# A change to a kernel

A Trainium2 kernel in Tile for eight cores. Each change is traced through the code before it is run; then its result is given, and at the end why.

## The inputs

From the reference program:

~~~python
D_MODEL = 2048
BATCH = 1
SEQ = 256
DEPTH = 1
CHUNK = 64
EPS = 1e-6
HALF_STEP = 0.5
D_FF = 5632
CONV_DIM = 1024
CONV_WIDTH = 31
RET_HEADS = 4
RET_QK_DIM = 256
RET_V_DIM = 512
RET_QK = RET_HEADS * RET_QK_DIM
RET_V = RET_HEADS * RET_V_DIM
ROPE_BASE = 10000.0
N_MOD_LAYER = 9
IN_COLS = 2 * CONV_DIM + 2 * RET_QK + 2 * RET_V + 2 * D_MODEL
kernel_name = "chunk_causal_conv_retention_hybrid"
_drawn_inputs = setup_float32
def setup_float32(seed: int = 0) -> dict:
    key = jax.random.key(0)
    ks = iter(jax.random.split(key, 32))
    L, D = DEPTH, D_MODEL
    def w(shape, fan_in):
        return jax.random.normal(next(ks), shape, jnp.float32) * (fan_in ** -0.5)
    def gain(shape):
        return 1.0 + 0.05 * jax.random.normal(next(ks), shape, jnp.float32)
    def bias(shape):
        return 0.02 * jax.random.normal(next(ks), shape, jnp.float32)
    return {
        "x": jax.random.normal(next(ks), (BATCH, SEQ, D), jnp.float32),
        "c": jax.random.normal(next(ks), (BATCH, D), jnp.float32),
        "ada_w": w((L, D, N_MOD_LAYER * D), D),
        "ada_b": bias((L, N_MOD_LAYER * D)),
        "ffn1_norm": gain((L, D)),
        "ffn1_w1": w((L, D, D_FF), D),
        "ffn1_w3": w((L, D, D_FF), D),
        "ffn1_w2": w((L, D_FF, D), D_FF),
        "mix_norm": gain((L, D)),
        "w_in": w((L, D, IN_COLS), D),
        "conv_dw_w": w((L, CONV_WIDTH, CONV_DIM), CONV_WIDTH),
        "conv_dw_b": bias((L, CONV_DIM)),
        "conv_ln_g": gain((L, CONV_DIM)),
        "conv_ln_b": bias((L, CONV_DIM)),
        "conv_pw_w": w((L, CONV_DIM, D), CONV_DIM),
        "ret_gn_g": gain((L, RET_V)),
        "ret_gn_b": bias((L, RET_V)),
        "ret_w_o": w((L, RET_V, D), RET_V),
        "w_out": w((L, D, D), D),
        "ffn2_norm": gain((L, D)),
        "ffn2_w1": w((L, D, D_FF), D),
        "ffn2_w3": w((L, D, D_FF), D),
        "ffn2_w2": w((L, D_FF, D), D_FF),
        "final_norm": gain((D,)),
        "ada_f_w": w((D, 2 * D), D),
        "ada_f_b": bias((2 * D,)),
    }
def setup_float32(seed=0):
    import zlib
    import numpy as np
    out = dict(_drawn_inputs(seed))
    spreads = {}
    factors = {'ffn1_norm': 2.854,
     'conv_dw_b': 8.0,
     'conv_ln_g': 5.811,
     'conv_ln_b': 34.281,
     'ret_gn_g': 4.753,
     'ret_gn_b': 30.437,
     'ffn2_norm': 3.407}
    for name, (base, spread) in spreads.items():
        noise = np.random.default_rng([zlib.crc32(name.encode()), seed]).standard_normal(out[name].shape)
        drawn = base * np.exp(spread * noise) if base else spread * noise
        out[name] = jnp.asarray(drawn.astype(out[name].dtype))
    for name, factor in factors.items():
        out[name] = (out[name] * factor).astype(out[name].dtype)
    return out
def setup_inputs():
    return {k: jnp.asarray(v).astype(jnp.bfloat16) for k, v in setup_float32(0).items()}
~~~

## The kernel

This version passes the check below. Parts that the changes do not touch are left out, as marked.

~~~python
import contextlib
import ml_dtypes
import numpy as np
import concourse.bass as bass
import concourse.tile as tile
from concourse import mybir
AF = mybir.ActivationFunctionType
OP = mybir.AluOpType
BF = mybir.dt.bfloat16
F32 = mybir.dt.float32
F16 = mybir.dt.float16
RG = [list(range(8))]
AX8 = ("core_a", "core_b", "hbm")
D = 2048
FF = 704
EPS = 1e-6
FLIGHT = 730 * 1024
KORD = [0, 2, 4, 6, 8, 10, 12, 14, 1, 3, 5, 7, 9, 11, 13, 15]
SMALL = 2.3
BIG = 3.3
def input_shard_spec():
    return {
        "x": (None, None, AX8),
        "ffn1_norm": (None, AX8),
        "mix_norm": (None, AX8),
        "ffn2_norm": (None, AX8),
        "final_norm": (AX8,),
        "ffn1_w1": (None, None, AX8),
        "ffn1_w3": (None, None, AX8),
# ... lines 30 to 36 stand in the diff
        "conv_ln_b": (None, AX8),
        "conv_pw_w": (None, None, AX8),
# ... lines 39 to 45 stand in the diff
    inv = 10000.0 ** (-np.arange(0, 256, 2, dtype=np.float64) / 256)
    ang = inv[:, None] * pos[None, :]
    rot = np.concatenate([np.cos(ang), np.sin(ang)], axis=1).astype(np.float32)
# ... lines 49 to 60 left out
class Order:
# ... lines 62 to 65 left out
    def spawn(self, gen):
        self.n += 1
        self.side.append((self.t, self.n, gen))
        self.run()
# ... lines 70 to 79 left out
    def pe(self, cost):
        self.t += cost
        self.run()
    def wait(self, events, key):
        while key not in events:
            self.t = max(self.t, min(e[0] for e in self.side))
            self.run()
def kernel(tc: tile.TileContext, ins: dict, outs: list) -> None:
# ... lines 88 to 93 left out
    V, S, G, T = nc.vector, nc.scalar, nc.gpsimd, nc.tensor
# ... lines 95 to 101 left out
    ):
# ... lines 103 to 107 left out
        def big(name):
            return pmm.tile([128, 512], F32, name=name, tag="mm")
        def small(name, shape=(128, 128), dt=F32):
            t = psm.tile([128, 2048 // mybir.dt.size(dt)], dt, name=name, tag="sm")
            n = 1
            for d in shape[1:]:
                n *= d
            v = t[:, 0:n]
            return v.rearrange("p (a b) -> p a b", a=shape[1]) if len(shape) == 3 else v
        def mm(out, lhsT, rhs, start, stop):
            T.matmul(out, lhsT, rhs, start=start, stop=stop, skip_group_check=True)
        chain = []
        def wload(out, in_):
# ... lines 121 to 144 left out
        def ktiles(ap2, k0, n, step=1):
            return ap2.rearrange("(k p) w -> p k w", p=128)[:, k0 : k0 + (n - 1) * step + 1 : step, :]
        def load_ada(j, name):
            t = wp.tile([128, 16, 256], BF, name=name, tag="ada", bufs=2)
            if j < 9:
                src = ins["ada_w"][0][:, bass.ds(spid * 256 + j * D, 256)]
            else:
                src = ins["ada_f_w"][:, bass.ds(spid * 256 + (j - 9) * D, 256)]
            for k in range(0, 16, 4):
                wload(t[:, k : k + 4, :], ktiles(src, k, 4))
            return t
        def load_ffn13(pre):
            ts = []
            for q in range(4):
                t = wp.tile([128, 4, 2 * FF + 64], BF, name=f"{pre}w13_{q}", tag="wf", bufs=8)
                for k in range(0, 4, 2):
                    k0 = KORD[4 * q + k]
                    wload(t[:, k : k + 2, 0:FF], ktiles(ins[pre + "w1"][0], k0, 2, 2))
                    wload(t[:, k : k + 2, FF + 64 : 2 * FF + 64], ktiles(ins[pre + "w3"][0], k0, 2, 2))
                ts.append(t)
            return ts
        def load_ffn2(pre):
            ts = []
# ... lines 168 to 180 stand in the diff
        rows1 = cp.tile([20, 128], BF, name="rows1")
        eye_f = cp.tile([128, 128], F32, name="eye_f")
        eye_b = cp.tile([128, 128], BF, name="eye_b")
        xin = cp.tile([128, 2, 256], BF, name="xin")
        S.dma_start(out=eye_b[:], in_=eye_d[:])
        S.dma_start(out=xin[:], in_=ins["x"][0].rearrange("(h p) f -> p h f", p=128))
        S.dma_start(out=rowsc[:], in_=ins["c"][0].rearrange("(k p) -> k p", p=128))
        S.dma_start(
            out=rows1[0:18, :],
# ... lines 190 to 197 stand in the diff
        aw_sc2 = load_ada(4, "aw_sc2")
        rot = cp.tile([128, 512], F16, name="rot")
        mask = cp.tile([128, 2, 128], F16, name="mask")
        sel = cp.tile([128, 2, 8], F32, name="sel")
        wi = [wp.tile([128, 4, 1536], BF, name=f"wi{q}", tag="wf", bufs=8) for q in range(4)]
# ... lines 203 to 205 left out
        aw_sh2 = load_ada(3, "aw_sh2")
# ... lines 207 to 210 left out
        wload(mask[:], mask_d[bass.ds(spid * 128, 128), :].rearrange("p (b c) -> p b c", b=2))
        wload(sel[:], sel_d[bass.ds(spid * 128, 128), :].rearrange("p (b c) -> p b c", b=2))
        for g in range(4):
            load_cols(512 + g * 256, spid * 256 + 4096 + g * 2048, 256)
# ... lines 215 to 232 stand in the diff
        rows2 = cp.tile([48, 128], BF, name="rows2")
        vecs = [
            ("mix_norm", ins["mix_norm"][0], 2),
            ("ffn2_norm", ins["ffn2_norm"][0], 2),
            ("final_norm", ins["final_norm"][:], 2),
# ... lines 238 to 243 left out
        col = {}
        at = 0
        for nm, src, n in vecs:
# ... lines 247 to 250 left out
        G.dma_start(out=rows2[at : at + 31, :], in_=ins["conv_dw_w"][0])
# ... lines 252 to 257 left out
        sch = Order()
        done = {}
# ... lines 260 to 263 left out
        def matvec(aw, bias, name):
            ps = small(name + "_ps", (128, 2))
            for t in range(2):
                for k in range(16):
                    mm(ps[:, t : t + 1], aw[:, k, t * 128 : (t + 1) * 128], cact[:, k : k + 1], k == 0, k == 15)
            m = cp.tile([128, 2], F32, name=name)
            V.tensor_tensor(m[:], ps, bias, OP.add)
            sch.t += 0.8
            return m
        def adab(j):
            return vt1[:, 2 * j : 2 * j + 2]
# ... lines 275 to 278 left out
        def half(g, name):
# ... lines 280 to 282 left out
        pool_last, pool_sends = [], []
# ... lines 284 to 290 left out
        def pool_step(ins):
            if pool_last:
                behind(ins, pool_last[-1])
            pool_last.append(ins)
        def sent(lead):
            ready, _, send, _ = nc.cur_bb.bb.instructions[-4:]
            if len(pool_sends) >= lead:
# ... lines 298 to 311 stand in the diff
            sent(3)
        def pow_rstd(ms, name, n=1):
            r = ap.tile([128, 2], F32, name=name, tag="rstd", bufs=4)
            i = G.tensor_tensor(r[:, 0:n], ms, nhalf[:, 0:n], OP.pow)
            pool_step(i.ins)
            return r
        def bcast(out_ps, vec):
            mm(out_ps, vec.to_broadcast([128, 128]), eye_f[:], True, True)
# ... lines 320 to 325 stand in the diff
        for h in range(2):
            ps = small(f"xtp{h}", (128, 2, 128), BF)
            for f in range(2):
                T.transpose(ps[:, f, :], xin[:, h, f * 128 : (f + 1) * 128], eye_b[:])
            V.tensor_copy(xT[h][:], ps)
            sq = f256(f"sq1{h}")
            S.activation(sq[:], xT[h][:], AF.Square)
            sq1.append(sq)
        ps = small("vtc", (128, 16), BF)
        T.transpose(ps, rowsc[:], eye_b[0:16, 0:16])
        cact = cp.tile([128, 16], BF, name="cact")
        S.activation(cact[:], ps, AF.Silu)
        ps = small("ss1", (128, 2))
        for h in range(2):
            for f in range(2):
                mm(ps[:, h : h + 1], sq1[h][:, f, :], ones_f[:], f == 0, f == 1)
# ... lines 342 to 368 stand in the diff
        vt2 = cp.tile([128, 48], F32, name="vt2s")
        dwd = cp.tile([128, 31, 128], BF, name="dwd")
        def prep_vt2():
            ps = small("vt2", (128, 48), BF)
            T.transpose(ps, rows2[:], eye_b[0:48, 0:48])
            V.tensor_copy(vt2[:], ps)
            for w in range(31):
# ... lines 376 to 413 stand in the diff
            bc = small(f"bc_{tag}")
            bcast(bc, r[:, 0:1])
            xn = f256(f"xn_{tag}")
            V.tensor_tensor(xn[:], xs[:], bc.unsqueeze(1).to_broadcast([128, 2, 128]), OP.mult)
            ho = ap.tile([128, 2, 128], BF, name=f"ho_{tag}", tag="ho", bufs=2)
# ... lines 419 to 436 stand in the diff
                        emit(ps[:, q * 128 : (q + 1) * 128], 2 * (4 * b + q) + f)
                        if q < 3:
                            sch.pe(cost / 4)
                    dst = send[:, 4 * b : 4 * b + 4, :]
                    src = ps[:].rearrange("p (a t) -> p a t", a=4)
                    if b == 0:
                        S.copy(dst, src)
                    else:
# ... lines 445 to 456 stand in the diff
            base = 640 if i == 10 else (i % 2) * (FF + 64) + (i // 2) * 128
            return w[n // 4][:, n % 4, base : base + 128]
        def copy_tail(t, k):
            S.copy(t[:, k : k + 2, FF : FF + 64], t[:, k : k + 2, 2 * FF : 2 * FF + 64])
        def ffn_act(u1, u3, dst, p, tag):
            s = ap.tile([128, 256], BF, name=f"s_{tag}", tag="sil", bufs=3)
            sz = 1
            for d in u1.shape[1:]:
                sz *= d
            sv = s[0:p, 0:sz]
            if len(u1.shape) == 3:
                sv = sv.rearrange("p (a b) -> p a b", a=u1.shape[1])
# ... lines 469 to 491 stand in the diff
                ps = big(f"up{tag}_{b}")
# ... lines 493 to 508 stand in the diff
                    for q in range(4):
                        j = 2 * (4 * (b % 2) + q) + b // 2
# ... lines 511 to 533 stand in the diff
                m = matvec(aw, bias, name)
                if gain == "half":
                    m = half(m, name + "h")
                elif gain is not None:
# ... lines 538 to 560 stand in the diff
            ps = small(f"s2_{tag}", (128, 2))
            for q, src in enumerate((data, sq)):
                for f in range(nt):
                    mm(ps[:, q : q + 1], src[:, f, :], ones_f[:], f == 0, f == nt - 1)
            sch.t += 0.3 * nt
# ... lines 566 to 572 stand in the diff
                sm = ap.tile([128, 2, 8], F32, name=f"s2m_{tag}", tag="s2m", bufs=2)
                V.tensor_tensor(sm[:], sa[:].rearrange("p r q -> p q r"), sel[:], OP.mult)
                V.tensor_reduce(tot[:], sm[:], mybir.AxisListType.X, OP.add)
            else:
                V.tensor_reduce(tot[:], sa[:].rearrange("p r q -> p q r"), mybir.AxisListType.X, OP.add)
# ... lines 578 to 594 left out
        def in_abq(h):
            ts = slice(h * 128, (h + 1) * 128)
            pair = [big(f"mx0{h}"), big(f"mxq{h}")]
            for i in range(4):
# ... lines 599 to 606 left out
                if i == 3:
                    t1, t2 = f256(f"t1{h}"), f256(f"t2{h}")
                    u = ps[:, 0:256].rearrange("p (f t) -> p f t", f=2)
                    cosb = rot[:, ts].unsqueeze(1).to_broadcast([128, 2, 128])
                    sinb = rot[:, 256 + h * 128 : 384 + h * 128].unsqueeze(1).to_broadcast([128, 2, 128])
                    V.tensor_tensor(t1[:], u, cosb, OP.mult)
                    V.tensor_tensor(t2[:], u, sinb, OP.mult)
                    qs = ap.tile([128, 2, 128], BF, name=f"qs{h}", tag="qs", bufs=2)
# ... lines 615 to 621 stand in the diff
            cps = big(f"cv{h}")
            for w in range(31):
                mm(cps[:, 0:128], dwd[:, w, :], ybuf[:, h * 128 + w : h * 128 + w + 128], w == 0, w == 30)
            yc, ysq = f256(f"yc{h}", 1), f256(f"ysq{h}", 1)
            db = vt2[:, col["dw_b"] : col["dw_b"] + 1]
            S.activation(yc[:, 0, :], cps[:, 0:128], AF.Identity, bias=db)
            S.activation(ysq[:, 0, :], cps[:, 0:128], AF.Square, bias=db)
            def ln():
# ... lines 630 to 633 left out
                S.activation(
# ... lines 635 to 637 left out
                    bias=vt2[:, col["ln_b"] : col["ln_b"] + 1],
                    scale=vt2[:, col["ln_g"] : col["ln_g"] + 1],
                )
                done[f"ln{h}"] = True
            sch.spawn(ln())
            sch.pe(2.0)
# ... lines 644 to 650 stand in the diff
            ps = big(f"mx2{h}")
            for i in range(2):
                proj(ps[:, i * 128 : (i + 1) * 128], 768 + i * 128, h)
                if i == 1:
                    S.activation(sg[h][:], ps[:, 0:256].rearrange("p (f t) -> p f t", f=2), AF.Silu)
                sch.pe(0.52)
        def gates(h):
            ps = big(f"mx3{h}")
            for i in range(4):
                proj(ps[:, i * 128 : (i + 1) * 128], 1024 + i * 128, h)
                if i == 3:
                    S.activation(tg[h][:], ps[:].rearrange("p (f t) -> p f t", f=4), AF.Tanh, scale=0.5)
                sch.pe(0.52)
# ... lines 664 to 670 stand in the diff
            for n, (mh, kind) in enumerate(blocks):
                for f in range(2):
                    mm(
# ... lines 674 to 702 left out
            for f in range(2):
                V.tensor_scalar(
# ... lines 705 to 707 left out
                    vt2[:, col["gn_b"] + f : col["gn_b"] + f + 1],
                    OP.mult,
                    OP.add,
                )
# ... lines 712 to 724 stand in the diff
                    mm(
                        ps[:, i * 128 : (i + 1) * 128],
                        wpw[:, k, i * 128 : (i + 1) * 128],
                        zall[h][:, k, 0, :],
                        k == 0,
                        k == 7,
                    )
            m = ap.tile([128, 4, 128], F32, name=f"m{h}", tag="m", bufs=1)
            mb = ap.tile([128, 2, 128], BF, name=f"mb{h}", tag="mb", bufs=2)
            V.scalar_tensor_tensor(
                m[:, 0:2], tg[h][:, 0:2], 1.0, ps[:, 0:256].rearrange("p (f t) -> p f t", f=2), OP.add, OP.mult
            )
            sch.pe(1.0)
            for i in range(2):
                o = big(f"yr{h}{i}")[:, 0:128]
                for k in range(16):
                    if k == 8:
                        sch.pe(0.52)
# ... lines 743 to 755 stand in the diff
        sch.wait(done, "n20")
        in_abq(0)
        sch.spawn(delayed(4.5, attend(0)))
        conv(0)
# ... lines 760 to 808 stand in the diff
~~~

## The check

Each version is built for the chip and then run in the instruction-level simulator with its race detector on. The run must end, and the outputs must be finite and agree with the reference within bounds. A version can fail by a data race, a semaphore race, a deadlock, NaN or inf, wrong values, a read of memory that it has not written, or a refusal by the build. The simulator fills memory that was never written with NaN and refuses most reads of bytes that still belong to an earlier tile. Tile gives a tile its slot at its first write; tiles of one tag take their slots in the order in which the code first writes them, while other ready work may be reordered; a deadlock over slots is found when the kernel is built.

## Change 1, to the kernel above

~~~diff
--- before.py
+++ after.py
@@ -30,7 +30,7 @@
         "ffn1_w2": (None, AX8, None),
         "ffn2_w1": (None, None, AX8),
         "ffn2_w3": (None, None, AX8),
-        "ffn2_w2": (None, AX8, None),
+        "ffn2_w2": (None, None, AX8),
         "conv_dw_w": (None, None, AX8),
         "conv_dw_b": (None, AX8),
         "conv_ln_g": (None, AX8),
@@ -39,7 +39,7 @@
         "ret_gn_g": (None, AX8),
         "ret_gn_b": (None, AX8),
         "ret_w_o": (None, None, AX8),
-        "w_out": (None, AX8, None),
+        "w_out": (None, None, AX8),
     }
 def _tables():
     pos = np.arange(256, dtype=np.float64)
@@ -168,13 +168,23 @@
             for q in range(2):
                 t = wp.tile([128, 3, D], BF, name=f"{pre}w2_{q}", tag="wf", bufs=8)
                 w = ins[pre + "w2"][0]
-                if q == 1:
-                    G.memset(t[64:128, 2, :], 0.0)
                 for k in range(3):
                     p = 64 if q * 3 + k == 5 else 128
                     r = q * 384 + k * 128
                     for c in range(0, D, 1024):
                         wload(t[0:p, k, c : c + 1024], w[r : r + p, c : c + 1024])
+                ts.append(t)
+            return ts
+        def load_w2b():
+            w = ins["ffn2_w2"][0].rearrange("(r q) c -> q r c", r=8)
+            ts = []
+            for q in range(2):
+                t = wp.tile([128, 24, 256], BF, name=f"w2b_{q}", tag="wf", bufs=8)
+                for b in range(3):
+                    at = (3 * q + b) * 128
+                    p = min(128, FF - at)
+                    for r in (0, 4):
+                        wload(t[0:p, 8 * b + r : 8 * b + r + 4, :], w[at : at + p, r : r + 4, :])
                 ts.append(t)
             return ts
         rowsc = cp.tile([16, 128], BF, name="rowsc")
@@ -190,8 +200,8 @@
             in_=ins["ada_b"][0].rearrange("(j q p) -> j q p", j=9, p=128)[:, bass.ds(apid * 2, 2), :],
         )
         S.dma_start(out=rows1[18:20, :], in_=ins["ffn1_norm"][0].rearrange("(k p) -> k p", p=128))
+        aw_sh1 = load_ada(0, "aw_sh1")
         aw_sc1 = load_ada(1, "aw_sc1")
-        aw_sh1 = load_ada(0, "aw_sh1")
         w13 = load_ffn13("ffn1_")
         w2 = load_ffn2("ffn1_")
         aw_g1 = load_ada(2, "aw_g1")
@@ -215,18 +225,17 @@
         aw_g2 = load_ada(5, "aw_g2")
         wpw = wp.tile([128, 8, 256], BF, name="wpw")
         wro = wp.tile([128, 16, 256], BF, name="wro")
-        wout = wp.tile([128, 2, D], BF, name="wout")
+        wout = wp.tile([128, 16, 256], BF, name="wout")
         for k in range(0, 8, 4):
             wload(wpw[:, k : k + 4], ktiles(ins["conv_pw_w"][0], k, 4))
         aw_sc3 = load_ada(7, "aw_sc3")
         for k in range(0, 16, 4):
             wload(wro[:, k : k + 4], ktiles(ins["ret_w_o"][0], k, 4))
-        for k in range(2):
-            for c in range(0, D, 1024):
-                wload(wout[:, k, c : c + 1024], ins["w_out"][0][k * 128 : (k + 1) * 128, c : c + 1024])
+        for k in range(0, 16, 4):
+            wload(wout[:, k : k + 4], ktiles(ins["w_out"][0], k, 4))
         aw_sh3 = load_ada(6, "aw_sh3")
         w13b = load_ffn13("ffn2_")
-        w2b = load_ffn2("ffn2_")
+        w2b = load_w2b()
         aw_g3 = load_ada(8, "aw_g3")
         aw_scf = load_ada(10, "aw_scf")
         aw_shf = load_ada(9, "aw_shf")
@@ -298,14 +307,16 @@
                 behind(ready, pool_sends[-lead])
             pool_step(send)
             pool_sends.append(send)
-        def gather(dst, src, stream, pattern="R p f -> S p R f", lead=2):
-            with tc.collective(replica_groups=RG, shared_outs=[dst], sems=1, stream=stream) as cc:
+        def turn():
+            return f"s{len(pool_sends) % 8}"
+        def gather(dst, src, lead=2):
+            with tc.collective(replica_groups=RG, shared_outs=[dst], sems=1, stream=turn()) as cc:
                 (recv,) = cc.sems
-                inc = cc.remote_dma_broadcast_einops(dst, src, remote_sem=recv, repeat=pattern)
+                inc = cc.remote_dma_broadcast_einops(dst, src, remote_sem=recv, repeat="R p f -> S p R f")
                 cc.wait_inc(recv, inc, acquire=[dst])
             sent(lead)
-        def all_to_all(dst, src, stream):
-            with tc.collective(replica_groups=RG, shared_outs=[dst], sems=1, stream=stream) as cc:
+        def all_to_all(dst, src):
+            with tc.collective(replica_groups=RG, shared_outs=[dst], sems=1, stream=turn()) as cc:
                 (recv,) = cc.sems
                 inc = cc.remote_dma_broadcast_einops(dst, src, remote_sem=recv, rearrange="R p S f -> S p R f")
                 cc.wait_inc(recv, inc, acquire=[dst])
@@ -320,6 +331,8 @@
             sch.t += 0.22
         def f256(name, nt=2):
             return ap.tile([128, nt, 128], F32, name=name, tag="f256" if nt == 2 else "f128", bufs=7 if nt == 2 else 4)
+        def wide(name, h, n=2048):
+            return ap.tile([128, 8 * 258], BF, name=name, tag=f"qk{h}", bufs=1)[:, 0:n]
         V.tensor_copy(eye_f[:], eye_b[:])
         xT = [ap.tile([128, 2, 128], F32, name=f"xT{h}") for h in range(2)]
         sq1 = []
@@ -342,27 +355,27 @@
         ss1 = cp.tile([128, 2], F32, name="ss1b")
         V.tensor_copy(ss1[:], ps)
         ssa1 = cp.tile([128, 8, 2], F32, name="ssa1")
-        gather(ssa1[:], ss1[:], "st0", lead=9)
+        gather(ssa1[:], ss1[:], lead=9)
         ps = small("vt1", (128, 20), BF)
         T.transpose(ps, rows1[:], eye_b[0:20, 0:20])
         vt1 = cp.tile([128, 20], F32, name="vt1s")
         V.tensor_copy(vt1[:], ps)
+        sh1 = matvec(aw_sh1, adab(0), "sh1")
+        sha = cp.tile([128, 8, 2], F32, name="sha")
+        gather(sha[:], sh1[:], lead=9)
         sc1 = matvec(aw_sc1, adab(1), "sc1")
         gs1 = gain_scale(sc1, vt1[:, 18:20], "gs1")
-        raw = [ap.tile([128, 8, 256], BF, name=f"raw{f}", tag=f"qk{f}", bufs=1) for f in range(2)]
+        raw = [wide(f"raw{f}", f).rearrange("p (r t) -> p r t", r=8) for f in range(2)]
         xs1 = ap.tile([128, 2, 2, 128], BF, name="xs1")
         for f in range(2):
             for h in range(2):
                 V.tensor_scalar(xs1[:, f, h, :], xT[h][:, f, :], gs1[:, f : f + 1], None, OP.mult)
-            gather(raw[f][:], xs1[:, f].rearrange("p h t -> p (h t)"), f"h{f}", lead=9)
+            gather(raw[f], xs1[:, f].rearrange("p h t -> p (h t)"), lead=9)
         tot = cp.tile([128, 2], F32, name="tot1")
         V.tensor_reduce(tot[:], ssa1[:].rearrange("p r q -> p q r"), mybir.AxisListType.X, OP.add)
         ms = cp.tile([128, 2], F32, name="ms1")
         V.tensor_scalar(ms[:], tot[:], 1.0 / D, EPS, OP.mult, OP.add)
         r1 = pow_rstd(ms[:], "rstd1", 2)
-        sh1 = matvec(aw_sh1, adab(0), "sh1")
-        sha = cp.tile([128, 8, 2], F32, name="sha")
-        gather(sha[:], sh1[:], "st1", lead=9)
         bc1 = small("bc1", (128, 2, 128))
         for h in range(2):
             bcast(bc1[:, h, :], r1[:, h : h + 1])
@@ -376,38 +389,52 @@
                 G.tensor_scalar(
                     dwd[:, w, :], eye_f[:], vt2[:, col["dw"] + w : col["dw"] + w + 1], 0.5, OP.mult, OP.mult
                 )
-        hT2 = ap.tile([128, 2, 16, 128], BF, name="hT2")
-        def norm_steps(h, gs, sh, tag, got, g):
-            xs, sq = f256(f"xs_{tag}"), f256(f"sq_{tag}")
+        hT2 = ap.tile([128, 2, 8, 258], BF, name="hT2")
+        def hk(h, k):
+            return hT2[:, h, k // 2, (k % 2) * 128 : (k % 2) * 128 + 128]
+        def residual(h, tag, g, got, acc):
+            sq = f256(f"sq_{tag}")
             while g not in mods:
                 yield 0.3
             for f in range(2):
                 x = xT[h][:, f, :]
-                part = ap.tile([128, 128], F32, name=f"rs_{tag}{f}", tag="rs", bufs=2)
-                V.tensor_reduce(part[:], got[:, f].rearrange("p r t -> p t r"), mybir.AxisListType.X, OP.add)
-                V.scalar_tensor_tensor(x, part[:], mods[g][:, f : f + 1], x, OP.mult, OP.add)
+                if got is not None:
+                    part = ap.tile([128, 128], F32, name=f"rs_{tag}{f}", tag="rs", bufs=2)[:]
+                    V.tensor_reduce(part, got[:, f].rearrange("p r t -> p t r"), mybir.AxisListType.X, OP.add)
+                else:
+                    part = acc[:, f * 128 : (f + 1) * 128]
+                V.scalar_tensor_tensor(x, part, mods[g][:, f : f + 1], x, OP.mult, OP.add)
                 S.activation(sq[:, f, :], x, AF.Square)
-                if f == 0:
+                if f == 0 and got is not None:
                     yield 1.2
             yield 0.5
+            return sq
+        def square_sums(tag, sq):
             ps = small(f"ss_{tag}", (128, 1))
             for f in range(2):
                 mm(ps, sq[:, f, :], ones_f[:], f == 0, f == 1)
             sch.t += 0.4
+            return ps
+        def power(tag, parts):
+            tot = ap.tile([128, 1], F32, name=f"tot_{tag}", tag="tot", bufs=4)
+            V.tensor_reduce(tot[:], parts.rearrange("p r o -> p (r o)"), mybir.AxisListType.X, OP.add)
+            ms = ap.tile([128, 1], F32, name=f"ms_{tag}", tag="ms", bufs=4)
+            V.tensor_scalar(ms[:], tot[:], 1.0 / D, EPS, OP.mult, OP.add)
+            return pow_rstd(ms[:], f"rstd_{tag}")
+        def norm_steps(h, gs, sh, tag, g, got=None, acc=None):
+            sq = yield from residual(h, tag, g, got, acc)
+            xs = f256(f"xs_{tag}")
+            ps = square_sums(tag, sq)
             ss = ap.tile([128, 1], F32, name=f"ssb_{tag}", tag="ssb", bufs=4)
             V.tensor_copy(ss[:], ps)
             ssa = ap.tile([128, 8, 1], F32, name=f"ssa_{tag}", tag="ssa", bufs=4)
-            gather(ssa[:], ss[:], f"st{h}", lead=3)
+            gather(ssa[:], ss[:], lead=3)
             yield SMALL
             while gs not in mods:
                 yield 0.3
             for f in range(2):
                 V.tensor_scalar(xs[:, f, :], xT[h][:, f, :], mods[gs][:, f : f + 1], None, OP.mult)
-            tot = ap.tile([128, 1], F32, name=f"tot_{tag}", tag="tot", bufs=4)
-            V.tensor_reduce(tot[:], ssa[:].rearrange("p r o -> p (r o)"), mybir.AxisListType.X, OP.add)
-            ms = ap.tile([128, 1], F32, name=f"ms_{tag}", tag="ms", bufs=4)
-            V.tensor_scalar(ms[:], tot[:], 1.0 / D, EPS, OP.mult, OP.add)
-            r = pow_rstd(ms[:], f"rstd_{tag}")
+            r = power(tag, ssa[:])
             yield 1.0
             while sh not in mods:
                 yield 0.3
@@ -419,18 +446,17 @@
             for f in range(2):
                 V.tensor_scalar(ho[:, f, :], xn[:, f, :], mods[sh][:, f : f + 1], None, OP.add)
             return ho
-        def norm_chain(h, gs, sh, tag, got, g):
-            yield BIG - 0.6
-            ho = yield from norm_steps(h, gs, sh, tag, got, g)
-            gather(
-                hT2[:, h].rearrange("p (r f) t -> p r (f t)", r=8), ho[:].rearrange("p f t -> p (f t)"), f"h{h}"
-            )
+        def norm_chain(h, gs, sh, tag, g, got=None, acc=None):
+            if got is not None:
+                yield BIG - 0.6
+            ho = yield from norm_steps(h, gs, sh, tag, g, got, acc)
+            gather(hT2[:, h, :, 0:256], ho[:].rearrange("p f t -> p (f t)"))
             yield 1.0 + BIG
             done[tag] = True
         def send_halves(h, tag, emit, cost, between=None):
-            got = ap.tile([128, 2, 8, 128], BF, name=f"got_{tag}", tag=f"qk{h}", bufs=1)
-            for f in range(2):
-                send = ap.tile([128, 8, 128], BF, name=f"send_{tag}{f}", tag="send", bufs=3)
+            got = wide(f"got_{tag}", h).rearrange("p (f r t) -> p f r t", f=2, r=8)
+            for f in range(2):
+                send = send_buf()
                 for b in range(2):
                     ps = big(f"dn{tag}_{f}{b}")
                     for q in range(4):
@@ -445,12 +471,17 @@
                         V.tensor_copy(dst, src)
                     if f == 1 and b == 1:
                         break
-                    if b == 1 and between:
+                    if b == 0 and f == 0 and between:
                         between()
                     sch.pe(cost / 4)
-                all_to_all(got[:, f], send[:], f"a{h}{f}")
+                all_to_all(got[:, f], send)
             sch.t += cost / 4
             return got
+        sends = ap.tile([128, 3, 8, 128], BF, name="sends", tag="zx", bufs=1)
+        nsend = [0]
+        def send_buf():
+            nsend[0] += 1
+            return sends[:, nsend[0] % 3]
         aT = ap.tile([128, 2, 6, 128], BF, name="aT")
         V.memset(aT[64:128, :, 5, :], 0.0)
         def w13_tile(w, n, i):
@@ -469,23 +500,45 @@
             S.activation(sv, u1, AF.Silu)
             V.tensor_tensor(dst, sv, u3, OP.mult)
         def up_first(w, tag):
-            ps = [big(f"up{tag}_{b}") for b in range(6)]
+            ps = [big(f"up{tag}_{b}") for b in range(4)]
             for n, k in enumerate(KORD):
-                hk = raw[k % 2][:, k // 2, :]
+                hr = raw[k % 2][:, k // 2, :]
+                if n == 8:
+                    V.memset(w2[1][64:128, 2, :], 0.0)
                 if n % 2 == 0:
                     copy_tail(w[n // 4], n % 4)
-                V.tensor_tensor(hk.rearrange("p (h t) -> p h t", h=2), hk.rearrange("p (h t) -> p h t", h=2), bc1, OP.mult)
-                S.activation(hk, hk, AF.Identity, bias=sha[:, k // 2, k % 2 : k % 2 + 1])
-                for i in range(11):
-                    o = ps[i // 2][:, (i % 2) * 256 : (i % 2) * 256 + 256]
-                    mm(o, w13_tile(w, n, i), hk, n == 0 and i % 2 == 0, n == 15)
-                sch.pe(1.35)
-            for b in range(5):
-                v = ps[b][:].rearrange("p (i h t) -> p i h t", i=2, h=2)
-                ffn_act(v[:, 0], v[:, 1], aT[:, :, b, :], 128, f"{tag}{b}_")
-            v = ps[5][:, 0:256].rearrange("p (h t) -> p h t", h=2)
-            ffn_act(v[0:64], v[64:128], aT[0:64, :, 5, :], 64, f"{tag}t_")
+                V.tensor_tensor(hr.rearrange("p (h t) -> p h t", h=2), hr.rearrange("p (h t) -> p h t", h=2), bc1, OP.mult)
+                S.activation(hr, hr, AF.Identity, bias=sha[:, k // 2, k % 2 : k % 2 + 1])
+                for i in range(2):
+                    mm(ps[0][:, i * 256 : i * 256 + 256], w13_tile(w, n, i), hr, n == 0 and i == 0, n == 15)
+                for i in range(9):
+                    o = ps[1 + i // 4][:, (i % 4) * 128 : (i % 4) * 128 + 128]
+                    mm(o, w13_tile(w, n, i + 2), hr[:, 0:128], n == 0 and i % 4 == 0, n == 15)
+                sch.pe(0.9)
+            v = ps[0][:].rearrange("p (i h t) -> p i h t", i=2, h=2)
+            ffn_act(v[:, 0], v[:, 1], aT[:, :, 0, :], 128, f"{tag}0_")
+            for b in range(2):
+                v = ps[1 + b][:].rearrange("p (j i t) -> p j i t", i=2, t=128)
+                ffn_act(v[:, :, 0], v[:, :, 1], aT[:, 0, 1 + 2 * b : 3 + 2 * b, :], 128, f"{tag}{1 + b}_")
+            ffn_act(ps[3][0:64, 0:128], ps[3][64:128, 0:128], aT[0:64, 0, 5, :], 64, f"{tag}t_")
+        def up_rest(w, tag, bs):
+            for b in bs:
+                ps = big(f"up{tag}_{b}")
+                v = ps[:].rearrange("p (i t) -> p i t", i=4)
+                for i in range(2 * b, min(2 * b + 2, 11)):
+                    for n, k in enumerate(KORD):
+                        mm(v[:, i % 2], w13_tile(w, n, i), raw[k % 2][:, k // 2, 128:256], n == 0, n == 15)
+                        if n == 7:
+                            sch.pe(0.52)
+                    if i < 10:
+                        sch.pe(0.52)
+                if b == 5:
+                    ffn_act(v[0:64, 0], v[64:128, 0], aT[0:64, 1, 5, :], 64, f"{tag}t_")
+                    sch.pe(0.52)
+                else:
+                    ffn_act(v[:, 0], v[:, 1], aT[:, 1, b, :], 128, f"{tag}{b}_")
         def up_half(w, h, tag, extra={}):
+            every = wp.tile([128, 3, 8, 2, 128], BF, name=f"aT_{tag}", tag="wf", bufs=8)
             for b in range(6):
                 if b in extra:
                     extra[b]()
@@ -493,16 +546,46 @@
                 v = ps[:].rearrange("p (i t) -> p i t", i=4)
                 for i in range(2 * b, min(2 * b + 2, 11)):
                     for n, k in enumerate(KORD):
-                        mm(v[:, i % 2], w13_tile(w, n, i), hT2[:, h, k, :], n == 0, n == 15)
+                        mm(v[:, i % 2], w13_tile(w, n, i), hk(h, k), n == 0, n == 15)
                         if n == 7:
                             sch.pe(0.52)
                     if i == 10:
                         ffn_act(v[0:64, 0], v[64:128, 0], aT[0:64, h, 5, :], 64, f"{tag}t_")
                     elif i % 2 == 1:
                         ffn_act(v[:, 0], v[:, 1], aT[:, h, b, :], 128, f"{tag}{i}_")
+                    if b % 2 == 1 and (i % 2 == 1 or i == 10):
+                        gather(
+                            every[:, b // 2].rearrange("p r b t -> p r (b t)"),
+                            aT[:, h, b - 1 : b + 1, :].rearrange("p b t -> p (b t)"),
+                            lead=3,
+                        )
                     sch.pe(0.52)
-        def down_first(w, h, tag, between):
-            got = ap.tile([128, 2, 8, 128], BF, name=f"got_{tag}", tag=f"qk{h}", bufs=1)
+            return every
+        def up_half_first(w, h, tag):
+            every = wp.tile([128, 3, 8, 2, 128], BF, name=f"aT_{tag}", tag="wf", bufs=8)
+            ps = [big(f"up{tag}_{b}") for b in range(3)]
+            for n, k in enumerate(KORD):
+                if n % 2 == 0:
+                    copy_tail(w[n // 4], n % 4)
+                for i in range(11):
+                    o = ps[i // 4][:, (i % 4) * 128 : (i % 4) * 128 + 128]
+                    mm(o, w13_tile(w, n, i), hk(h, k), n == 0 and i % 4 == 0, n == 15)
+                sch.pe(0.73)
+            for b in range(3):
+                v = ps[b][:].rearrange("p (j i t) -> p j i t", i=2, t=128)
+                if b < 2:
+                    ffn_act(v[:, :, 0], v[:, :, 1], aT[:, h, 2 * b : 2 * b + 2, :], 128, f"{tag}{b}_")
+                else:
+                    ffn_act(v[:, 0, 0], v[:, 0, 1], aT[:, h, 4, :], 128, f"{tag}{b}_")
+                    ffn_act(v[0:64, 1, 0], v[64:128, 1, 0], aT[0:64, h, 5, :], 64, f"{tag}t_")
+                gather(
+                    every[:, b].rearrange("p r b t -> p r (b t)"),
+                    aT[:, h, 2 * b : 2 * b + 2, :].rearrange("p b t -> p (b t)"),
+                    lead=3,
+                )
+            return every
+        def down_first(w, h, tag):
+            got = hT2[:, 1 - h].rearrange("p r t -> p (r t)")[:, 0:2048].rearrange("p (f r t) -> p f r t", f=2, r=8)
             ps = [big(f"dn{tag}_{b}") for b in range(4)]
             for k in range(6):
                 for b in range(4):
@@ -511,23 +594,26 @@
                         o = ps[b][:, q * 128 : (q + 1) * 128]
                         mm(o, w[k // 3][:, k % 3, j * 128 : (j + 1) * 128], aT[:, h, k, :], k == 0 and q == 0, k == 5)
                 sch.pe(1.05)
-                if k == 3:
-                    between()
-            for f in range(2):
-                send = ap.tile([128, 8, 128], BF, name=f"send_{tag}{f}", tag="send", bufs=3)
+            for f in range(2):
+                send = send_buf()
                 for b in range(2):
                     src = ps[2 * f + b][:].rearrange("p (a t) -> p a t", a=4)
                     (S.copy if b == 0 else V.tensor_copy)(send[:, 4 * b : 4 * b + 4, :], src)
-                all_to_all(got[:, f], send[:], f"a{h}{f}")
+                all_to_all(got[:, f], send)
             return got
         def down_half(w, h, tag, between=None):
             def emit(o, j):
                 for k in range(6):
                     mm(o, w[k // 3][:, k % 3, j * 128 : (j + 1) * 128], aT[:, h, k, :], k == 0, k == 5)
             return send_halves(h, tag, emit, 1.6, between)
+        def down_piece(ps, every, i):
+            for n in range(16):
+                k = 16 * i + n
+                mm(ps[:, 0:256], every[:, i, n % 8, n // 8, :], w2b[k // 24][:, k % 24, :], k == 0, k == 47)
         sch.t = 0.0
         prep_vt2()
         up_first(w13, "f1")
+        up_rest(w13, "f1r", (1, 2))
         mods = {}
         def mod(name, aw, bias, gain=None):
             def run():
@@ -538,23 +624,26 @@
                     m = gain_scale(m, vt2[:, col[gain] : col[gain] + 2], name + "g")
                 mods[name] = m
             return run
-        rs0 = down_first(w2, 0, "f10", mod("g1", aw_g1, adab(2), "half"))
-        sch.spawn(norm_chain(0, "sc2", "sh2", "n20", rs0, "g1"))
-        rs1 = down_half(w2, 1, "f11")
-        sch.spawn(norm_chain(1, "sc2", "sh2", "n21", rs1, "g1"))
+        rs0 = down_first(w2, 0, "f10")
+        sch.spawn(norm_chain(0, "sc2", "sh2", "n20", "g1", got=rs0))
+        up_rest(w13, "f1r", (3,))
+        mod("g1", aw_g1, adab(2), "half")()
+        up_rest(w13, "f1r", (4,))
         mod("sc2", aw_sc2, adab(4), "mix_norm")()
-        mod("sh2", aw_sh2, adab(3))()
+        up_rest(w13, "f1r", (5,))
+        rs1 = down_half(w2, 1, "f11", mod("sh2", aw_sh2, adab(3)))
+        sch.spawn(norm_chain(1, "sc2", "sh2", "n21", "g1", got=rs1))
         ybuf = ap.tile([128, 288], BF, name="ybuf")
         V.memset(ybuf[:, 0:30], 0.0)
         zall = {}
-        qkall = [ap.tile([128, 8, 2, 128], BF, name=f"qk{h}", tag=f"qk{h}", bufs=1) for h in range(2)]
+        qkall = [wide(f"qk{h}", h) for h in range(2)]
         vtok = [ap.tile([128, 256], BF, name=f"vtok{h}") for h in range(2)]
         zs = [ap.tile([128, 3, 128], BF, name=f"zs{h}") for h in range(2)]
         sg = [ap.tile([128, 2, 128], BF, name=f"sg{h}") for h in range(2)]
         tg = [ap.tile([128, 4, 128], BF, name=f"tg{h}") for h in range(2)]
         def proj(o, lo, h):
             for k in range(16):
-                mm(o, wi[k // 4][:, k % 4, lo : lo + 128], hT2[:, h, k, :], k == 0, k == 15)
+                mm(o, wi[k // 4][:, k % 4, lo : lo + 128], hk(h, k), k == 0, k == 15)
                 if k == 7:
                     sch.pe(0.52)
         def two_stats(h, tag, data, sq, nt, n, pair):
@@ -566,7 +655,7 @@
             ss = ap.tile([128, 2], F32, name=f"s2b_{tag}", tag="s2b", bufs=4)
             V.tensor_copy(ss[:], ps)
             sa = ap.tile([128, 8, 2], F32, name=f"s2a_{tag}", tag="s2a", bufs=4)
-            gather(sa[:], ss[:], f"st{h}", lead=3)
+            gather(sa[:], ss[:], lead=3)
             yield SMALL
             tot = ap.tile([128, 2], F32, name=f"s2t_{tag}", tag="s2t", bufs=4)
             if pair:
@@ -615,7 +704,7 @@
                     V.tensor_tensor(qs[:, 0, :], t1[:, 0, :], t2[:, 1, :], OP.subtract)
                     V.tensor_tensor(qs[:, 1, :], t2[:, 0, :], t1[:, 1, :], OP.add)
                     gather(
-                        qkall[h][:].rearrange("p r f t -> p r (f t)"), qs[:].rearrange("p f t -> p (f t)"), f"q{h}"
+                        qkall[h].rearrange("p (r t) -> p r t", r=8), qs[:].rearrange("p f t -> p (f t)")
                     )
                 sch.pe(0.52)
         def conv(h):
@@ -644,7 +733,7 @@
         def in_v(h):
             ps = big(f"mx1{h}")
             for k in range(16):
-                mm(ps[:, 0:256], hT2[:, h, k, :], wi[k // 4][:, k % 4, 512:768], k == 0, k == 15)
+                mm(ps[:, 0:256], hk(h, k), wi[k // 4][:, k % 4, 512:768], k == 0, k == 15)
             S.copy(vtok[h][:], ps[:, 0:256])
             sch.pe(2.1)
         def in_g(h):
@@ -664,7 +753,7 @@
         def attend(h):
             qoff = (tpid // 2) * 512
             koff = (tpid // 2) * 512 + 256
-            flat = [q[:].rearrange("p r f t -> p (r f t)") for q in qkall]
+            flat = qkall
             ps = big(f"sc{h}")
             blocks = [(h, 0)] if h == 0 else [(1, 0), (0, 1)]
             pT = ap.tile([128, 2, 128], BF, name=f"pT{h}", tag="pT", bufs=2)
@@ -712,13 +801,14 @@
             V.tensor_tensor(zs[h][:, 1:3, :], on[:], sg[h][:], OP.mult)
             while f"ln{h}" not in done:
                 yield 0.3
-            zall[h] = ap.tile([128, 8, 3, 128], BF, name=f"zall{h}", tag="zall", bufs=1)
+            zall[h] = ap.tile([128, 8, 3, 128], BF, name=f"zall{h}", tag="zx" if h else "zall", bufs=1)
             gather(
-                zall[h][:].rearrange("p r f t -> p r (f t)"), zs[h][:].rearrange("p f t -> p (f t)"), f"q{h}"
+                zall[h][:].rearrange("p r f t -> p r (f t)"), zs[h][:].rearrange("p f t -> p (f t)")
             )
             yield 1.5 + BIG
             done[f"z{h}"] = True
         def branch_out(h):
+            every = wide(f"mb{h}", h).rearrange("p (i r t) -> p i r t", i=2, r=8)
             ps = big(f"yo{h}")
             for i in range(2):
                 for k in range(8):
@@ -743,13 +833,32 @@
                     mm(o, wro[:, k, i * 128 : (i + 1) * 128], zall[h][:, k // 2, 1 + k % 2, :], k == 0, k == 15)
                 V.scalar_tensor_tensor(m[:, 2 + i], tg[h][:, 2 + i], 1.0, o, OP.add, OP.mult)
                 V.tensor_tensor(mb[:, i], m[:, i], m[:, 2 + i], OP.add)
+                gather(every[:, i], mb[:, i], lead=3)
                 sch.pe(0.52)
-            return mb
-        def mix_down(h, mb):
-            def emit(o, j):
-                for k in range(2):
-                    mm(o, wout[:, k, j * 128 : (j + 1) * 128], mb[:, k, :], k == 0, k == 1)
-            return send_halves(h, f"mo{h}", emit, 0.53)
+            return every
+        def mix_chain(h, every, gs, sh, tag, g):
+            yield BIG - 1.0
+            ps = big(f"mo{h}")
+            for i in range(2):
+                for r in range(8):
+                    for f in range(2):
+                        mm(
+                            ps[:, f * 128 : (f + 1) * 128],
+                            wout[:, 2 * r + i, f * 128 : (f + 1) * 128],
+                            every[:, i, r, :],
+                            i == 0 and r == 0 and f == 0,
+                            i == 1 and r == 7,
+                        )
+                sch.t += 1.05
+                yield 0.1
+            yield 0.3
+            yield from norm_chain(h, gs, sh, tag, g, acc=ps)
+        def to_tokens(h):
+            ps = small(f"tok{h}", (128, 256))
+            for f in range(2):
+                T.transpose(ps[:, f * 128 : (f + 1) * 128], xT[h][:, f, :], eye_f[:])
+            V.tensor_copy(xT[h][:].rearrange("p f t -> p (f t)"), ps)
+            sch.t += 0.4
         def delayed(d, gen):
             yield d
             yield from gen
@@ -760,49 +869,84 @@
         in_v(0)
         in_g(0)
         sch.wait(done, "n21")
+        gates(0)
         in_abq(1)
         conv(1)
         in_v(1)
         sch.spawn(attend(1))
+        mod("g2", aw_g2, adab(5), "half")()
+        sch.wait(done, "z0")
+        sch.spawn(mix_chain(0, branch_out(0), "sc3", "sh3", "n30", "g2"))
         in_g(1)
-        mod("g2", aw_g2, adab(5), "half")()
-        gates(0)
         mod("sc3", aw_sc3, adab(7), "ffn2_norm")()
-        sch.wait(done, "z0")
-        mb0 = branch_out(0)
-        rs0 = mix_down(0, mb0)
-        sch.spawn(norm_chain(0, "sc3", "sh3", "n30", rs0, "g2"))
         gates(1)
         mod("sh3", aw_sh3, adab(6))()
         sch.wait(done, "z1")
-        mb1 = branch_out(1)
-        rs1 = mix_down(1, mb1)
-        sch.spawn(norm_chain(1, "sc3", "sh3", "n31", rs1, "g2"))
-        yall = [ap.tile([128, 8, 256], BF, name=f"yall{h}", tag=f"qk{h}", bufs=1) for h in range(2)]
-        def finish(h, rs):
-            yield BIG - 0.6
-            ho = yield from norm_steps(h, "scf", "shf", f"nf{h}", rs, "g3")
-            yield 0.9
-            ps = small(f"ft{h}", (128, 256), BF)
-            for f in range(2):
-                T.transpose(ps[:, f * 128 : (f + 1) * 128], ho[:, f, :], eye_b[:])
-            yt = ap.tile([128, 256], BF, name=f"yt{h}")
-            V.tensor_copy(yt[:], ps)
-            gather(yall[h][:], yt[:], f"h{h}")
-            nc.sync.dma_start(
-                out=outs[0][0][h * 128 : (h + 1) * 128, :], in_=yall[h][:].rearrange("p r f -> p (r f)")
-            )
+        sch.spawn(mix_chain(1, branch_out(1), "sc3", "sh3", "n31", "g2"))
+        rows_f = {}
+        def row(name, vec):
+            ps = small(name + "_rp", (128, 256))
+            for f in range(2):
+                bcast(ps[:, f * 128 : (f + 1) * 128], vec[:, f : f + 1])
+            if name == "shf":
+                t = f256("shf_row")[:].rearrange("p f t -> p (f t)")
+            else:
+                t = cp.tile([128, 256], F32, name=name + "_row")[:]
+            V.tensor_copy(t, ps)
+            rows_f[name] = t
+        shB = wp.tile([128, 8, 256], F32, name="shB", tag="ada", bufs=2)
+        def shift_rows():
+            mod("shf", aw_shf, vt2[:, col["fb"] : col["fb"] + 2])()
+            row("shf", mods["shf"])
+            gather(shB[:], rows_f["shf"][:], lead=3)
+        def scale_rows():
+            mod("scf", aw_scf, vt2[:, col["fb"] + 2 : col["fb"] + 4], "final_norm")()
+            row("scf", mods["scf"])
+        def gate_rows():
+            mod("g3", aw_g3, adab(8), "half")()
+            row("g3", mods["g3"])
+        def outputs(h, ps):
+            x = f256(f"xo{h}")[:].rearrange("p f t -> p (f t)")
+            sq = f256(f"sqo{h}")[:].rearrange("p f t -> p (f t)")
+            yt = ap.tile([128, 258], BF, name=f"yt{h}")
+            V.tensor_tensor(x, ps[:, 0:256], rows_f["g3"][:], OP.mult)
+            V.tensor_tensor(x, x, xT[h][:].rearrange("p f t -> p (f t)"), OP.add)
+            S.activation(sq, x, AF.Square, accum_out=yt[:, 256:258].bitcast(F32))
+            V.tensor_tensor(yt[:, 0:256], x, rows_f["scf"][:], OP.mult)
+            ya = wide(f"yall{h}", h, 8 * 258).rearrange("p (r f) -> p r f", r=8)
+            gather(ya, yt[:])
+            yield BIG
+            r = power(f"f{h}", ya[:, :, 256:258].bitcast(F32))
+            yield 1.0
+            o = outs[0][0][h * 128 : (h + 1) * 128, :].rearrange("p (r f) -> p r f", r=8)
+            scaled = []
+            for q in range(5, 8):
+                y = f256(f"ys{h}{q}")[:].rearrange("p f t -> p (f t)")
+                S.activation(y, ya[:, q, 0:256], AF.Identity, scale=r[:, 0:1])
+                scaled.append(y)
+            for q0, q1 in ((0, 2), (2, 5)):
+                y = ya[:, q0:q1, 0:256]
+                V.scalar_tensor_tensor(y, y, r[:, 0:1], shB[:, q0:q1, :], OP.mult, OP.add)
+                nc.sync.dma_start(out=o[:, q0:q1, :], in_=y)
+            for q in range(5, 8):
+                pool_step(G.tensor_tensor(ya[:, q, 0:256], scaled[q - 5], shB[:, q, :], OP.add).ins)
+            nc.sync.dma_start(out=o[:, 5:8, :], in_=ya[:, 5:8, 0:256])
             done[f"fin{h}"] = True
-        for t in w13b:
-            for k in (0, 2):
-                copy_tail(t, k)
+        V.memset(w2b[1][64:128, 16:24, :], 0.0)
         sch.wait(done, "n30")
-        up_half(w13b, 0, "f20", {5: mod("g3", aw_g3, adab(8), "half")})
-        rs0 = down_half(w2b, 0, "f20", mod("scf", aw_scf, vt2[:, col["fb"] + 2 : col["fb"] + 4], "final_norm"))
-        sch.spawn(finish(0, rs0))
+        every0 = up_half_first(w13b, 0, "f20")
         sch.wait(done, "n31")
-        up_half(w13b, 1, "f21", {1: mod("shf", aw_shf, vt2[:, col["fb"] : col["fb"] + 2])})
-        rs1 = down_half(w2b, 1, "f21")
-        sch.spawn(finish(1, rs1))
+        every1 = up_half(w13b, 1, "f21", {1: lambda: to_tokens(0), 3: lambda: to_tokens(1)})
+        dn = [big(f"dn2{h}") for h in range(2)]
+        for i, rows in enumerate((gate_rows, scale_rows, shift_rows)):
+            down_piece(dn[0], every0, i)
+            sch.pe(2.1)
+            rows()
+            sch.pe(0.4)
+        sch.spawn(outputs(0, dn[0]))
+        for i in range(3):
+            down_piece(dn[1], every1, i)
+            sch.pe(2.1)
+        sch.spawn(outputs(1, dn[1]))
         sch.wait(done, "fin1")
         sch.wait(done, "fin0")
~~~

### Trace

1. Hunks in order.
- `ffn2_w2` and `w_out` become column-sharded: local [5632,256] and [2048,256].
- `load_ffn2` loses its G.memset. `load_w2b` is new, tag wf.
- aw_sh1 loads before aw_sc1. `wout` becomes [128,16,256].
- `gather` and `all_to_all` take their stream from `turn()`.
- `wide` gives 2064-element tiles under tags qk0 and qk1.
- The sh1 matvec and gather move ahead of sc1.
- hT2 becomes [128,2,8,258] with `hk`; the norm code is split up.
- `sends` (tag zx) replaces the send tiles.
- New: `up_rest`, `up_half_first`, `down_piece`, `mix_chain`, `to_tokens`, `outputs`, rows, shB in tag ada, `every` in tag wf.

2. Zero rows of w2. With q=1, k=2, p is 64, so DMA fills w2[1][0:64,2]. Are rows 64:128 written before the first matmul over k=5? `V.memset(w2[1][64:128, 2, :], 0.0)` runs at n==8 of `up_first`, before `down_first`. The DMA takes the other 64 partitions, so nothing overlaps. aT[64:128,:,5] is also zeroed. Closed.

3. `load_w2b` indices. For q=1, b=2, at=640 and p=64; blocks 16..23 have only 64 rows, and `V.memset(w2b[1][64:128, 16:24, :], 0.0)` covers the rest. In `down_piece`, i=0, n=0 gives k=0: block 0, rank 0. i=1, n=9 gives k=25: w2b[1][:,1], which is block 3, rank 1, against every[:,1,1,1], block 2*1+1=3, rank 1. i=2, n=15 gives k=47: w2b[1][:,23], block 5, rank 7, against every[:,2,7,1]. Source row is r*704+at+p, matching the w1 shard. Start at k==0, stop at k==47, each half in its own bank tile. The values agree.

4. PSUM flags in `up_first`. ps[0] holds tiles 0 and 1 at 256 columns; tiles 2..5 go to ps[1], 6..9 to ps[2], 10 to ps[3]. Start is set only on the first matmul of each bank. By the Trainium skill's PSUM page that first matmul clears the bits of the whole bank, so the other column groups overwrite and then add. Columns are disjoint. In `mix_chain` start holds only for i=r=f=0, the same sound form. `up_half_first` puts tiles 8, 9, 10 at columns 0, 128, 256 of ps[2]; v[:,1,0] is tile 10, and columns 384:512 are never read. Four banks are now held instead of six.

5. `up_rest`. Blocks 1..4 use two tiles, block 5 only i=10. It reads `raw[...][:,k//2,128:256]`, already normalised in place by `up_first`. Each group finishes before the next start in its bank. aT[:,1,0] came from ps[0]. All six blocks of half 1 exist before `down_half(w2, 1, ...)`.

6. `down_first` sends into hT2[:,1], 2048 of 2064 contiguous elements. Does anything else need that half? n21 gathers there later, after `rs1`. n20 reads got and then gathers into hT2[:,0]. A core's n21 ready signal is the dst's dependency, and the residual reads are earlier accesses of the same tile. `hk` reads only columns 0:256, which the gather fills. No hole.

7. Tag wf, 8 slots of 12288 B. w13 takes 4 and w2 takes 2; wi0 and wi1 take the last two; wi2 and wi3 wait for w13 tiles, whose last reader is up_rest(5), ahead of the first proj. w13b needs two w13 and two w2 slots, released after `down_half`. w2b follows the first wi releases, `every` the later ones. `every` is 3*8*2*128*2=12288 B and w2b 24*256*2=12288 B, within the slot. The V.memset of w2b[1] waits for gates(1), which precedes it. No cycle.

8. Tag ada, 2 slots of 8192 B. First writes: sh1, sc1, g1, sc2, sh2, g2, sc3, sh3, g3, scf, shf, shB. Matvecs run in the order of the loads. shB is 8*256*4=8192 B and takes the slot of aw_scf, read in `scale_rows`, before `shift_rows`. No cycle.

9. Tags qk0/qk1. qk0: raw0, qkall0, mb0, yall0. qk1: raw1, got_f11, qkall1, mb1, yall1. mb0 waits for attend(1)'s reads of qkall0; attend(1) is spawned before branch_out(0), and its inputs come from in_abq(1)'s earlier gather. Its inner yields are partly left out. No printed later Pool step is required by those reads.

10. zx: `send_buf` is called four times, with indices 1, 2, 0, 1; the reuse overlaps the same bytes of one tile and is tracked. After f11 no caller remains, so zall[1] can take the slot (both 6144 B).

11. Streams. Eight names cycle. Could two collectives on one name be open at once? With lead 3, ready n is behind send n-3, and a send needs every core's ready, so all cores have issued send n-6, which follows n-8. The lead=9 gathers number four, indices 0..3. Every core emits the same sequence. How the builder allots semaphores per stream is not printed.

12. `mix_chain`: wout tile 2*r+i holds rows r*256+i*128, and every[:,i,r] holds that rank's block i. `residual` with acc has one PSUM input and SBUF x, legal. g2 is set before branch_out(0).

13. Tail. `to_tokens` runs after both n30 and n31 are done, so no feature-layout reader of xT remains; fp32 transposes go to an fp32 tile. `row` gives out[i,j]=vec[j]. yt columns 256:258 are bytes 512..515; row pitch is 516, a multiple of 4, so the fp32 view is aligned (SBUF page), and in ya 512+516r is too. In `power`, "p r o -> p (r o)" merges r at pitch 129 with o of size 1, expressible as one stride. Squares sum before scaling, per token; result is x*gs*r+sh. shB arrives by a tracked gather. `ys` reads precede the Pool overwrite of the same ya columns. GpSimd operands are all SBUF.

14. f256 has 7 buffers: shf_row, xo, sqo and three ys per half are released in order. Space grows by about 2.2 KiB (two 1024 B rows plus padding); the total cannot be formed.

15. No fault closes onto a line. The riskiest access is the fp32 sum carried inside bf16 yt and ya; `accum_out=yt[:, 256:258].bitcast(F32)` writes it before `gather(ya, yt[:])`, aligned. Remaining doubt: stream reuse, space and the strided merge. The version is expected to pass.

Verdict before the run: it passes the check (chance of passing: 74 in 100).

### Result

The version produced NaN or inf.

~~~text
concourse.bass_interp.WorkerFailure: Worker process crashed during simulation: 4 (exit code 1), 7 (exit code 1)
Worker 4 raised bass_rust.NonfiniteError: yt0_2946 has 1 nan elements, 0.0030281007751937986%
(The other workers' errors are in this exception's `raised`, and on stderr.)
~~~

## Trying a fix

The message is worker 4's; worker 7's text is not printed. It finds 1 NaN in `yt0_2946`, and 0.00302810 % of 128 x 258 = 33024 elements is that one. `yt` is bf16, but the change's `accum_out=yt[:, 256:258].bitcast(F32)` puts an fp32 sum into its last two columns, and `gather(ya, yt[:])` reads all 258 as bf16. The low 16 bits of a finite sum are arbitrary mantissa bits; with bits 7 to 14 all ones and any of the low seven set they read as a bf16 NaN. Over 128 partitions that is about an even chance per core and half. A repair has to keep every gathered element finite at the dtype under which the gather reads it. Sending the sum as a rounded bf16 value plus its bf16 remainder does so in the same two columns, for both halves, without depending on how views are checked.

~~~diff
--- before.py
+++ after.py
@@ -912,10 +912,15 @@
             V.tensor_tensor(x, ps[:, 0:256], rows_f["g3"][:], OP.mult)
             V.tensor_tensor(x, x, xT[h][:].rearrange("p f t -> p (f t)"), OP.add)
-            S.activation(sq, x, AF.Square, accum_out=yt[:, 256:258].bitcast(F32))
+            ss = ap.tile([128, 1], F32, name=f"sso{h}", tag="ssb", bufs=4)
+            S.activation(sq, x, AF.Square, accum_out=ss[:])
+            V.tensor_copy(yt[:, 256:257], ss[:])
+            V.tensor_tensor(yt[:, 257:258], ss[:], yt[:, 256:257], OP.subtract)
             V.tensor_tensor(yt[:, 0:256], x, rows_f["scf"][:], OP.mult)
             ya = wide(f"yall{h}", h, 8 * 258).rearrange("p (r f) -> p r f", r=8)
             gather(ya, yt[:])
             yield BIG
-            r = power(f"f{h}", ya[:, :, 256:258].bitcast(F32))
+            parts = ap.tile([128, 8, 1], F32, name=f"sp{h}", tag="s2m", bufs=2)
+            V.tensor_tensor(parts[:], ya[:, :, 256:257], ya[:, :, 257:258], OP.add)
+            r = power(f"f{h}", parts[:])
             yield 1.0
             o = outs[0][0][h * 128 : (h + 1) * 128, :].rearrange("p (r f) -> p r f", r=8)
~~~

Both extra columns are now real bf16 numbers, and their sum keeps about 16 bits, well finer than the bf16 output. The new tiles reuse tags `ssb` and `s2m`, whose earlier users are finished by then, so no space is added; 4 and 32 bytes fit those slots. The strided fp32 merge in `power` disappears as well. What remains is a fault after the gather that the NaN stop hid, in the output stage or the final values. Chance of passing: 85 in 100.

The patched version passed the check.

The patched version passes; it was not run on a chip. The patch removes what the check reported: no gathered element is half of an fp32 value any more. It answers the simulator's check; it mends no value that a chip would be expected to get wrong. It gives up the exact fp32 sum for one of about 16 bits, and adds a copy, a subtraction and an addition per half. "about an even chance per core and half" is too high: with evenly spread bits, 128 partitions at about 1 in 258 give roughly 39%.

## Why change 1 failed

The message shows what was counted: one NaN among the 33024 bf16 elements of `yt0`. It does not name the access. That the count follows the dtype under which an access reads the bytes, and that the access was `gather(ya, yt[:])`, is inferred: that gather is the printed access that reads all 258 columns as bf16. Before the change no printed gather read an fp32 value as bf16: the sums went as fp32 tiles of their own, `ss` into `ssa`.

On a chip only the checker objects to the failing version: source and destination share a dtype, so the DMA moves bytes without a cast, and `power` reads the columns as fp32 (not run).

The trace in hindsight. Step 13 went wrong by an omission, and the verdict of step 15 followed from it. What step 13 says of the addresses holds: for the write it checked the byte alignment of `yt[:, 256:258].bitcast(F32)` (512 and 512+516r, both right). Step 15 called this the riskiest access and closed it by the alignment and by the write coming before `gather(ya, yt[:])`. Both took bytes written as fp32 to be harmless under another dtype.

The printed code showed the mismatch: `yt` is declared `BF` and the gather has no bitcast, whereas `power(f"f{h}", ya[:, :, 256:258].bitcast(F32))` restores the dtype. Over eight cores and two halves there are 8*2*128 = 2048 low halves; with evenly spread bits about eight of them would be NaN, so a failure somewhere was nearly certain.

The patched version ran to the end and passed, so the stages after the gather hid no second fault that the check can see.

To carry over. When a change packs an fp32 value into columns of a bf16 tile, check the dtype of every access that covers those columns, copies and gathers included: under this simulator's NaN check the low half can read as NaN.
